# A change to a kernel

A Trainium2 kernel in Tile. Each change is traced through the code before it is run; then its result is given, and at the end why.

## The inputs

From the reference program:

~~~python
D_MODEL = 1024
BATCH = 1
SEQ = 2048
DEPTH = 1
DEC_BATCH = 8
DEC_SEQ = 16
PAST_LEN = 2048
CHUNK = 64
RET_HEADS = 4
RET_DK = 128
RET_DV = 128
RET_THETA = 10000.0
RET_W = RET_HEADS * RET_DV
SWA_HEADS = 8
SWA_KV_HEADS = 2
SWA_HD = 64
SWA_REP = SWA_HEADS // SWA_KV_HEADS
SWA_WINDOW = 128
SWA_NB = SWA_WINDOW // CHUNK
SWA_ROT_DIM = SWA_HD // 4
SWA_THETA = 500000.0
SWA_W = SWA_HEADS * SWA_HD
MIX_W = RET_W + SWA_W
D_FF = 4 * D_MODEL
PROJ_SPLITS = (RET_HEADS * RET_DK, RET_HEADS * RET_DK, RET_W, RET_W, SWA_W, SWA_KV_HEADS * SWA_HD, SWA_KV_HEADS * SWA_HD)
PROJ_OFFSETS = tuple(int(o) for o in np.cumsum(PROJ_SPLITS)[:-1])
PROJ_W = int(sum(PROJ_SPLITS))
ALPHA = (2.0 * DEPTH) ** 0.25
BETA = (8.0 * DEPTH) ** -0.25
LN_EPS = 1e-5
GN_EPS = 1e-5
NEG_INF = -1e30
kernel_name = "hybrid_retention_swa_streaming_step"
_drawn_inputs = setup_inputs
def setup_inputs(seed: int = 0) -> dict:
    key = jax.random.key(seed)
    ks = jax.random.split(key, 16)
    win = min(SWA_WINDOW, PAST_LEN)
    f32 = jnp.float32
    return {
        "x_prompt": jax.random.normal(ks[0], (BATCH, SEQ, D_MODEL), f32),
        "x_sample": jax.random.normal(ks[1], (DEC_BATCH, DEC_SEQ, D_MODEL), f32),
        "cache_swa_k": jax.random.normal(ks[2], (DEPTH, DEC_BATCH, win, SWA_KV_HEADS, SWA_HD), f32),
        "cache_swa_v": jax.random.normal(ks[3], (DEPTH, DEC_BATCH, win, SWA_KV_HEADS, SWA_HD), f32),
        "state_ret": 0.5 * jax.random.normal(ks[4], (DEPTH, DEC_BATCH, RET_HEADS, RET_DK, RET_DV), f32),
        "w_in": jax.random.normal(ks[5], (DEPTH, D_MODEL, PROJ_W), f32) * D_MODEL ** -0.5,
        "ret_gn_w": 1.0 + 0.02 * jax.random.normal(ks[6], (DEPTH, RET_W), f32),
        "swa_sinks": 0.5 * jax.random.normal(ks[7], (DEPTH, SWA_HEADS), f32),
        "w_out": jax.random.normal(ks[8], (DEPTH, MIX_W, D_MODEL), f32) * (MIX_W ** -0.5) * BETA,
        "ln1_w": 1.0 + 0.02 * jax.random.normal(ks[9], (DEPTH, D_MODEL), f32),
        "ln1_b": 0.02 * jax.random.normal(ks[10], (DEPTH, D_MODEL), f32),
        "w_up": jax.random.normal(ks[11], (DEPTH, D_MODEL, D_FF), f32) * D_MODEL ** -0.5,
        "w_down": jax.random.normal(ks[12], (DEPTH, D_FF, D_MODEL), f32) * (D_FF ** -0.5) * BETA,
        "ln2_w": 1.0 + 0.02 * jax.random.normal(ks[13], (DEPTH, D_MODEL), f32),
        "ln2_b": 0.02 * jax.random.normal(ks[14], (DEPTH, D_MODEL), f32),
    }
def setup_inputs(seed=0):
    import zlib
    import numpy as np
    out = dict(_drawn_inputs(seed))
    spreads = {}
    factors = {'ret_gn_w': 23.077,
     'swa_sinks': 64.0,
     'ln1_w': 2.733,
     'ln1_b': 2.766,
     'ln2_w': 7.536,
     'ln2_b': 7.888,
     'cache_swa_k': 2.799}
    for name, (base, spread) in spreads.items():
        noise = np.random.default_rng([zlib.crc32(name.encode()), seed]).standard_normal(out[name].shape)
        drawn = base * np.exp(spread * noise) if base else spread * noise
        out[name] = __import__('jax').numpy.asarray(drawn.astype(out[name].dtype))
    for name, factor in factors.items():
        out[name] = (out[name] * factor).astype(out[name].dtype)
    return out
~~~

## The kernel

This version passes the check below. Lines that stand in the diff are not repeated here, as marked.

~~~python
import math
from contextlib import ExitStack
import concourse.bass as bass
import concourse.tile as tile
from concourse import mybir
from concourse._compat import with_exitstack
F32 = mybir.dt.float32
F32R = mybir.dt.float32r
AF = mybir.ActivationFunctionType
ALU = mybir.AluOpType
AX = mybir.AxisListType
P = 128
DM = 1024
KT = 8
NT = 17
SAMPLE = 16
RH = 4
DK = 128
FB = 32
FG = 2
ALPHA = 2.0 ** 0.25
# ... lines 22 to 28 stand in the diff
C_BTRI = C_TRI + P
C_ID = C_BTRI + P
C_RS = C_ID + P
C_ALL = C_RS + NT * 16
def gamma_pow(h, e):
    return math.exp(math.log1p(-(2.0 ** (-5.0 - h))) * e)
class Order:
    def __init__(self):
        self.now = 0.0
        self.tasks = []
    def start(self, gen):
        t = [self.now, gen, False]
        self.tasks.append(t)
        self.step(t)
        return t
    def step(self, t):
        try:
            wait = next(t[1])
            t[0] = self.now + wait
        except StopIteration:
            t[2] = True
            self.tasks.remove(t)
    def pump(self):
        while self.tasks:
            t = min(self.tasks, key=lambda t: t[0])
            if t[0] > self.now:
                return
            self.step(t)
    def need(self, task):
        while not task[2]:
            t = min(self.tasks, key=lambda t: t[0])
            self.now = max(self.now, t[0])
            self.step(t)
@with_exitstack
def tile_layer(ctx: ExitStack, tc: tile.TileContext, A: dict, O: dict):
    nc = tc.nc
    cpool = ctx.enter_context(tc.tile_pool(name="cpool", bufs=1))
    sb = ctx.enter_context(tc.tile_pool(name="sb", bufs=1))
    psp = ctx.enter_context(tc.tile_pool(name="psp", bufs=1, space=bass.MemoryType.PSUM))
    ctx.enter_context(tc.manual_schedule(engines={mybir.EngineType.PE}))
    cnt = [0]
    ph = [""]
    pe = Order()
    def T(shape, tag, bufs, dt=F32):
        cnt[0] += 1
        return sb.tile(shape, dt, tag=tag, bufs=bufs, name=f"{tag}_{ph[0]}_{cnt[0]}")
    def act_tile():
        return T([P, KT, 384], "xT", 4, F32R)
    def w_tile():
        return T([P, DM], "w", 12, F32R)
    def raw_tile(shape):
        return T(shape, "raw", 3)
    def y_tile(shape):
        return T(shape, "y", 19)
    def u3(shape, dt=F32):
        return T(shape, "u3", 8, dt)
# ... lines 85 to 95 stand in the diff
    def mm_ps(shape):
        return bank(shape, "mm", 2)
    def ret_ps(shape):
        return bank(shape, "rt", 2)
    def swa_ps(shape):
        return bank(shape, "sw", 4)
    def matmul(out, lhsT, rhs, start, stop):
        n = 1
        for d in rhs.shape[1:]:
            n *= d
        nc.tensor.matmul(out, lhsT, rhs, start=start, stop=stop)
        pe.now += max(0.107, n * 0.422e-3) if rhs.dtype == F32R else max(0.214, n * 1.68e-3)
    def transpose(out, in_):
        nc.tensor.transpose(out, in_, ident)
        pe.now += 0.109
    cst = cpool.tile([P, C_ALL], F32, name="cst")
    ident = cst[:, C_ID:C_ID + P]
    tri = cst[:, C_TRI:C_TRI + P]
    btri = cst[:, C_BTRI:C_BTRI + P]
    smask = cst[:, C_SM:C_SM + 8]
    vec = cpool.tile([P, 16], F32, name="vec")
    gnh = cpool.tile([P, 4], F32, name="gnh")
# ... lines 118 to 124 stand in the diff
        nc.sync.dma_start(out=vec[:, 0:4], in_=A["gnw"])
        nc.sync.dma_start(out=vec[:, 4:9], in_=A["sink"])
        nc.vector.tensor_scalar_mul(gnh, vec[:, 0:4], 0.5)
        nc.vector.tensor_scalar_mul(nsink, sink, -1.0)
        nc.vector.memset(mhalf, -0.5)
    def split(dst_h, dst_l, src, l_eng):
        nc.scalar.copy(dst_h, src)
        l_eng.tensor_sub(dst_l, src, dst_h.bitcast(F32))
    def load_w(src, l_eng):
        raw = raw_tile([P, DM])
        nc.sync.dma_start(out=raw, in_=src)
        h, l = w_tile(), w_tile()
        split(h, l, raw, l_eng)
        return h, l
    def mm3(ps, lh, ll, rh, rl, first, last):
        pe.pump()
        matmul(ps, lh, rh, first, False)
        matmul(ps, lh, rl, False, False)
        matmul(ps, ll, rh, False, last)
    def rstd_of(var, eps):
        t = tiny(1)
        if isinstance(eps, float):
            nc.vector.tensor_scalar_add(t, var, eps)
        else:
            nc.vector.tensor_add(t, var, eps)
# ... lines 150 to 156 stand in the diff
        mv = tiny(2)
        nc.vector.bn_aggr(mv, st)
# ... lines 159 to 169 stand in the diff
        nc.sync.dma_start(out=b, in_=A["ln"][2 * i + 1].partition_broadcast(P))
        return w, b
    def rope_small(x, nh, t):
        c = cst[:, C_RS + 16 * t:C_RS + 16 * t + 8]
        s = cst[:, C_RS + 16 * t + 8:C_RS + 16 * t + 16]
        xv = x[:, :, 0:16].rearrange("p h (u f) -> p h u f", u=2)
        a, b = s05([P, nh, 2, 8]), s05([P, nh, 2, 8])
        nc.vector.tensor_mul(a, xv, c.unsqueeze(1).unsqueeze(1).broadcast_to([P, nh, 2, 8]))
# ... lines 178 to 193 stand in the diff
        nc.scalar.copy(kTall[:, (ti + 1) * P:(ti + 2) * P], tp)
    def sq_task(t, ps, qT):
        qs = u3([P, 8, 64])
        nc.scalar.mul(qs.rearrange("p h d -> p (h d)"), ps, 0.125)
        rope_small(qs, 8, t)
        yield 2.8
        tp = ret_ps([P, 4, P])
        for j in range(4):
# ... lines 202 to 208 stand in the diff
                continue
# ... lines 210 to 215 stand in the diff
                ps = swa_ps([P, 2, hi - lo])
# ... lines 217 to 253 stand in the diff
        for hb in range(2):
            kt = u3([P, 4, 144])
            nc.sync.dma_start(out=kt[:, :, 0:128], in_=A["ck"][4 * hb:4 * hb + 4].rearrange("b p k -> p b k"))
            ks = (ti + 1) * P + 64 * hb
            nc.vector.tensor_copy(kt[:, :, 128:144], kTall[:, ks:ks + 64].rearrange("p (b t) -> p b t", b=4))
            cv = u3([P, 4, P])
            nc.sync.dma_start(out=cv, in_=A["cv"][4 * hb:4 * hb + 4].rearrange("b k f -> k b f"))
            vn = u3([32, 4, P])
# ... lines 262 to 268 stand in the diff
                for i in range(2):
                    b = 4 * hb + 2 * pr + i
                    for g in range(2):
                        gs = slice(64 * g, 64 * g + 64)
                        matmul(ps[gs, i, :], qT[gs, 64 * b:64 * b + 64], kt[gs, 2 * pr + i, :], True, True)
                mx, nm, den, es, rec = tiny(2), tiny(2), tiny(2), tiny(2), tiny(2)
                nc.vector.tensor_reduce(mx, ps, AX.X, ALU.max)
                nc.vector.scalar_tensor_tensor(nm, mx, -1.0, nsink[:, 4:5].broadcast_to([P, 2]), ALU.mult, ALU.min)
                nc.vector.tensor_add(es, nm, sink[:, 4:5].broadcast_to([P, 2]))
                p = u3([P, 2, 160])
                nc.gpsimd.memset(p[:, :, 144:160], 0.0)
                for i in range(2):
                    nc.scalar.activation(p[:, i, 0:144], ps[:, i, :], AF.Exp, bias=nm[:, i:i + 1],
                                         accum_out=den[:, i:i + 1])
                nc.scalar.activation(es, es, AF.Exp)
                nc.vector.tensor_add(den, den, es)
                nc.vector.reciprocal(rec, den)
                for i in range(2):
                    nc.vector.tensor_scalar_mul(p[:, i, 0:144], p[:, i, 0:144], rec[:, i:i + 1])
                yield SWA_L1
                pt = swa_ps([P, 4, P])
                for i in range(2):
                    transpose(pt[:, i, :], p[:, i, 0:128])
                    transpose(pt[0:32, 2 + i, :], p[:, i, 128:160])
                pts = u3([P, 4, P])
                nc.scalar.copy(pts[:, 0:2, :], pt[:, 0:2, :])
                nc.vector.tensor_copy(pts[0:32, 2:4, :], pt[0:32, 2:4, :])
                yield 1.5
                ov = swa_ps([P, 2, P])
                for i in range(2):
                    n = 2 * pr + i
                    matmul(ov[:, i, :], cv[:, n, :], pts[:, i, :], True, False)
                    matmul(ov[:, i, :], vn[0:32, n, :], pts[0:32, 2 + i, :], False, True)
                for g in range(2):
                    gs = slice(64 * g, 64 * g + 64)
                    for i in range(2):
                        b = 4 * hb + 2 * pr + i
                        nc.vector.tensor_copy(mix[gs, :, 16 * b:16 * b + 16],
                                              ov[gs, i, 64 * g:64 * g + 64].rearrange("p (j t) -> p j t", j=4))
    def ret_task(t, h, ps, rope_t, mix):
        smp = t == SAMPLE
        col = h + (4 if smp else 0)
        r = s1([P, 2, 2, 64])
        a, b = s1([P, 2, 2, 64]), s1([P, 2, 2, 64])
        pq = ps[:, 0:256].rearrange("p (x u f) -> p x u f", x=2, u=2)
        nc.vector.tensor_mul(a, pq, rope_t[:, 0:64].unsqueeze(1).unsqueeze(1).broadcast_to([P, 2, 2, 64]))
        nc.vector.tensor_mul(b, pq, rope_t[:, 64:128].unsqueeze(1).unsqueeze(1).broadcast_to([P, 2, 2, 64]))
        v = s05([P, P])
# ... lines 317 to 323 stand in the diff
        q = r[:, 0].rearrange("p u f -> p (u f)")
        k = r[:, 1].rearrange("p u f -> p (u f)")
        vd = s05([P, P])
        nc.vector.tensor_scalar_mul(vd, v, cst[:, C_VS + col:C_VS + col + 1])
        yield RET_L0
        bk = ret_ps([P, 4, P])
        transpose(bk[:, 0, :], q)
        transpose(bk[:, 1, :], k)
        qk = a.rearrange("p x u f -> p x (u f)")
        nc.scalar.copy(qk, bk[:, 0:2, :])
        yield RET_L1
        sp, op, kv = bk[:, 2, :], bk[:, 3, :], bk[:, 0, :]
        matmul(sp, qk[:, 1, :], qk[:, 0, :], True, True)
        sm = s05([P, P])
        nc.vector.scalar_tensor_tensor(sm, sp, cst[:, C_KS + col:C_KS + col + 1], btri if smp else tri, ALU.mult, ALU.mult)
        yield RET_L2
        s = state[h]
        alone = t == 0
        matmul(op, sm, v, True, alone)
        if smp:
            for hb in range(2):
                sold = u3([P, 4, P])
                nc.sync.dma_start(out=sold, in_=A["st"][h][:, 4 * hb:4 * hb + 4, :])
                qp = u3([P, 640])
                nc.gpsimd.memset(qp, 0.0)
                nc.vector.tensor_copy(qp[:, 64 * hb:64 * hb + 576].rearrange("p (b x) -> p b x", x=144)[:, :, 0:16],
                                      qk[:, 0, 64 * hb:64 * hb + 64].rearrange("p (b x) -> p b x", x=16))
                vm = u3([P, 4, P])
                nc.vector.tensor_mul(vm, vd.unsqueeze(1).broadcast_to([P, 4, P]),
                                     smask[:, 4 * hb:4 * hb + 4].unsqueeze(2).broadcast_to([P, 4, P]))
                yield 4.0
                for i in range(4):
                    matmul(op, qp[:, P * i:P * i + P], sold[:, i, :], False, hb == 1 and i == 3)
                kvs = swa_ps([P, 512])
                matmul(kvs, k, vm.rearrange("p b e -> p (b e)"), True, True)
                sn = u3([P, 4, P])
                nc.vector.scalar_tensor_tensor(sn.rearrange("p b e -> p (b e)"), sold.rearrange("p b e -> p (b e)"),
                                               gamma_pow(h, 16), kvs, ALU.mult, ALU.add)
                nc.sync.dma_start(out=O["ret_s"][h][:, 4 * hb:4 * hb + 4, :], in_=sn)
        else:
            assert at[h] == t
            at[h] = t + 1
            if not alone:
                matmul(op, qk[:, 0, :], s, False, True)
            matmul(kv, k, vd, True, True)
            if alone:
                nc.vector.tensor_copy(s, kv)
            else:
                nc.vector.scalar_tensor_tensor(s, s, gamma_pow(h, P), kv, ALU.mult, ALU.add)
            if t == NT - 2:
                nc.sync.dma_start(out=O["ret_p"][h], in_=s)
        bs, mv = T([P, 6], "tiny12", 4), tiny(2)
# ... lines 376 to 382 stand in the diff
        transpose(bk[:, 1, :], m)
        nc.scalar.activation(mix[:, h, :], bk[:, 1, :], AF.Copy, scale=gnh[:, h:h + 1])
    def ln1_task(z, wt, bt, dst_h, dst_l):
        layer_norm(z, wt, bt)
        yield LN_L
        for i in range(2):
            tp = swa_ps([P, 4, P])
            for j in range(4):
                transpose(tp[:, j, :], z[i][:, P * j:P * j + P])
            dh, dl = dst_h[:, 4 * i:4 * i + 4, :], dst_l[:, 4 * i:4 * i + 4, :]
# ... lines 393 to 419 stand in the diff
            b, o = ti // 3, (ti % 3) * P
# ... lines 421 to 440 stand in the diff
            if ti == 0:
# ... lines 442 to 467 stand in the diff
                    mixr[ti] = y_tile([P, 4, P])
                if len(flight) == 2:
                    pe.need(flight.pop(0))
                ret_tasks[h, ti] = pe.start(ret_task(t, h, ps, rope[:, ti, :], mixr[ti]))
                flight.append(ret_tasks[h, ti])
        ph[0] = f"{gi}out"
        z = [[None, None] for _ in range(n)]
        lw, lb = load_ln(0)
        xH2 = [act_tile() for _ in range(2 * len(blocks))]
        ln_tasks = [None] * n
# ... lines 478 to 484 stand in the diff
                    pe.need(ret_tasks[h, ti])
                for half in (mixr[ti], mixs[ti]):
                    a, b = u3([P, 4, P], F32R), u3([P, 4, P], F32R)
                    split(a, b, half, nc.gpsimd)
                    mh.append(a)
                    ml.append(b)
                ps = mm_ps([P, 512])
                for kt in range(KT):
                    hw, lw_ = w[kt // 2]
# ... lines 494 to 500 stand in the diff
                if nh:
                    b, o = ti // 3, (ti % 3) * P
                    ln_tasks[ti] = pe.start(ln1_task(z[ti], lw, lb, xH2[2 * b][:, :, o:o + P], xH2[2 * b + 1][:, :, o:o + P]))
        ph[0] = f"{gi}mlp"
        lw, lb = load_ln(1)
        def up(fg):
            ws, hs = [], []
            for f in range(fg * FG, fg * FG + FG):
                ws.append(load_w(A["wup"][f], nc.gpsimd))
                hs.append((u3([P, 768], F32R), u3([P, 768], F32R)))
            order = [(i, b) for i in range(FG) for b in range(len(blocks))]
            if fg == 0:
                order = [(i, b) for b in range(len(blocks)) for i in range(FG)]
            for i, b in order:
                if fg == 0:
                    for ti in range(3 * b, 3 * b + len(blocks[b])):
                        pe.need(ln_tasks[ti])
                (wh, wl), (hh, hl) = ws[i], hs[i]
                wd = P * len(blocks[b])
                ps = swa_ps([P, wd])
# ... lines 521 to 556 stand in the diff
    c = np.zeros((P, C_ALL), np.float64)
    i = np.arange(P)
    for s in range(2):
        n = i % 16 if s else i
        L = 16 if s else P
        for h in range(RH):
            lg = np.log1p(-(2.0 ** (-5.0 - h)))
            c[:, C_KS + 4 * s + h] = np.exp(-lg * (n + 1.0)) * DK ** -0.5
            c[:, C_VS + 4 * s + h] = np.exp(lg * (L - 1.0 - n)) * DK ** -0.5
            c[:, C_E2 + 4 * s + h] = GN_EPS * np.exp(-2.0 * lg * (n + 1.0))
    c[:, C_SM:C_SM + 8] = (i[:, None] // 16) == np.arange(8)[None]
    tri = i[None, :] >= i[:, None]
    c[:, C_TRI:C_TRI + P] = tri
    c[:, C_BTRI:C_BTRI + P] = tri & ((i[None, :] // 16) == (i[:, None] // 16))
    c[:, C_ID:C_ID + P] = np.eye(P)
    pos = np.concatenate([np.arange(2048), 2048 + np.arange(P) % 16]).astype(f4)
    def angles(half, theta):
        inv = f4(theta) ** (-np.arange(half, dtype=f4) / f4(half))
        return (pos[:, None] * inv[None]).astype(np.float64)
    a = angles(8, 500000.0)
    rs = np.concatenate([np.cos(a), np.sin(a)], 1).reshape(NT, P, 16)
    c[:, C_RS:] = rs.transpose(1, 0, 2).reshape(P, NT * 16)
    a = angles(64, 10000.0)
    rope = np.concatenate([np.cos(a), np.sin(a)], 1).reshape(NT, P, P)
    return c.astype(f4), rope.astype(f4)
def kernel(**inputs):
    import numpy as np
    import concourse.bacc as _bacc
    import concourse.tile as _tile
    from concourse import mybir as _mybir
    from concourse.bass_utils import run_bass_kernel_spmd as _run
    I = {k: np.asarray(v) for k, v in inputs.items()}
    x = np.concatenate([I["x_prompt"].reshape(2048, DM), I["x_sample"].reshape(P, DM)], 0)
    xt = []
    for tiles in GROUPS:
        for b in range(0, len(tiles), 3):
            blk = tiles[b:b + 3]
            xb = x[blk[0] * P:(blk[-1] + 1) * P].T.reshape(4, 2, P, -1)
            xt.append(xb.transpose(0, 2, 1, 3).ravel())
    w_in = I["w_in"][0]
    def pieces(w, per):
        r, c = w.shape
        return w.reshape(r // (per * P), per, P, c).transpose(0, 2, 1, 3).reshape(-1, P, per * c)
    wret = np.stack([pieces(np.concatenate([w_in[:, 512 * i + P * h:512 * i + P * h + P] for i in range(4)], 1), 2)
                     for h in range(RH)])
    wsq = pieces(w_in[:, 2048:2560].reshape(DM, 2, 4, 64).transpose(0, 2, 1, 3).reshape(DM, 512), 2)
    wskv = pieces(w_in[:, 2560:2816], 4)
    w_out = I["w_out"][0]
    w_out = np.concatenate([w_out[:512], w_out[512:].reshape(2, 4, 64, DM).transpose(1, 0, 2, 3).reshape(512, DM)], 0)
    wout = np.stack([pieces(w_out[:, 512 * i:512 * i + 512], 2) for i in range(2)])
    wup = I["w_up"][0].reshape(KT, P, FB, P).transpose(2, 1, 0, 3).reshape(FB, P, DM)
    sinks = I["swa_sinks"][0]
    sink = np.concatenate([np.repeat(sinks.reshape(4, 2).T, 64, axis=0), np.repeat(sinks, 16)[:, None]], 1)
    cst, rope = _constants()
    arrays = {
        "cst": cst, "rope": rope, "xt": np.concatenate(xt), "xn": x.reshape(NT, P, DM),
        "wret": wret, "wsq": wsq, "wskv": wskv, "wout": wout, "wup": wup, "wdn": I["w_down"][0].reshape(FB, P, DM),
        "gnw": I["ret_gn_w"][0].reshape(4, P).T, "sink": sink,
        "ln": np.stack([I["ln1_w"][0], I["ln1_b"][0], I["ln2_w"][0], I["ln2_b"][0]]),
        "ck": I["cache_swa_k"][0].reshape(8, P, P).transpose(0, 2, 1), "cv": I["cache_swa_v"][0].reshape(8, P, P),
        "st": I["state_ret"][0].transpose(1, 2, 0, 3),
    }
    outs = {"y": (NT, P, DM), "swa_k_p": (P, P), "swa_v_p": (P, P), "ret_p": (4, P, P),
            "swa_k_s": (P, P), "swa_v_s": (P, P), "ret_s": (4, P, 8, P)}
    nc = _bacc.Bacc("TRN2", target_bir_lowering=False, num_devices=1)
    feeds, A, O = {}, {}, {}
    for k, a in arrays.items():
        a = np.ascontiguousarray(a)
        feeds[f"in_{k}_dram"] = a
        A[k] = nc.dram_tensor(f"in_{k}_dram", a.shape, _mybir.dt.from_np(a.dtype), kind="ExternalInput").ap()
    for k, s in outs.items():
        O[k] = nc.dram_tensor(f"out_{k}_dram", s, _mybir.dt.float32, kind="ExternalOutput").ap()
    with _tile.TileContext(nc) as tc:
        tile_layer(tc, A, O)
    res = _run(nc, [feeds], core_ids=[0]).results[0]
    R = {k: res[f"out_{k}_dram"] for k in outs}
    y = R["y"].reshape(NT * P, DM)
    return (y[:2048].reshape(1, 2048, DM), y[2048:].reshape(8, 16, DM),
            R["swa_k_p"].reshape(1, 1, P, 2, 64), R["swa_v_p"].reshape(1, 1, P, 2, 64), R["ret_p"].reshape(1, 1, 4, P, P),
            R["swa_k_s"].reshape(1, 8, 16, 2, 64), R["swa_v_s"].reshape(1, 8, 16, 2, 64),
            np.ascontiguousarray(R["ret_s"].transpose(2, 0, 1, 3)).reshape(1, 8, 4, P, P))
~~~

## The check

Each version is built for the chip and then run in the instruction-level simulator with its race detector on. The run must end, and the outputs must be finite and agree with the reference within bounds. A version can fail by a data race, a semaphore race, a deadlock, NaN or inf, wrong values, a read of memory that it has not written, or a refusal by the build. The simulator fills memory that was never written with NaN and refuses most reads of bytes that still belong to an earlier tile. Tile gives a tile its slot at its first write; tiles of one tag take their slots in the order in which the code first writes them, while other ready work may be reordered; a deadlock over slots is found when the kernel is built.

## Change 1, to the kernel above

~~~diff
--- before.py
+++ after.py
@@ -22,7 +22,7 @@
 LN_EPS = 1e-5
 GN_EPS = 1e-5
 GROUPS = [[0, 1, 2, 3, 4, 5], [6, 7, 8, 9, 10, 11], [12, 13, 14, 15, 16]]
-LAT = (5.0, 2.6, 1.2, 1.2, 3.2, 7.0)
+LAT = (6.0, 2.5, 2.8, 1.2, 1.2, 3.5, 8.0)
 C_KS, C_VS, C_E2 = 0, 8, 16
 C_SM = 24
 C_TRI = 32
@@ -85,11 +85,13 @@
     def s1(shape, dt=F32):
         return T(shape, "s1", 6, dt)
     def s05(shape):
-        return T(shape, "s05", 14)
+        return T(shape, "s05", 10)
     def tiny(n):
         return T([P, n], "tiny", 24)
-    def kv_tile(shape):
-        return T(shape, "kvln", 2)
+    def kv_tile(shape, dt=F32):
+        return T(shape, "kvln", 3, dt)
+    def xr_tile(shape):
+        return T(shape, "xr", 2)
     def bank(shape, tag, bufs):
         cnt[0] += 1
         return psp.tile(shape, F32, tag=tag, bufs=bufs, name=f"{tag}_{ph[0]}_{cnt[0]}")
@@ -118,7 +120,8 @@
     sink = vec[:, 4:9]
     nsink = cpool.tile([P, 5], F32, name="nsink")
     mhalf = cpool.tile([P, 1], F32, name="mhalf")
-    carry = cpool.tile([P, 2, P], F32, name="carry")
+    carry = cpool.tile([P, P], F32, name="carry")
+    carry_v = cpool.tile([P, 2, P], F32R, name="carry_v")
     state = [cpool.tile([P, P], F32, name=f"state{h}") for h in range(RH)]
     def load_constants():
         nc.sync.dma_start(out=cst, in_=A["cst"])
@@ -150,7 +153,7 @@
         r = tiny(1)
         nc.gpsimd.tensor_tensor(r, t, mhalf, ALU.pow)
         return r
-    def layer_norm(zs, wt, bt):
+    def layer_norm(zs, wt, bt, quick=False):
         st = T([P, 2, 6], "tiny12", 4)
         for i in range(2):
             nc.vector.bn_stats(st[:, i, :], zs[i])
@@ -159,11 +162,15 @@
         r = rstd_of(mv[:, 1:2], LN_EPS)
         nc.vector.scalar_tensor_tensor(zs[0], zs[0], mv[:, 0:1], wt[:, 0:512], ALU.subtract, ALU.mult)
         nc.vector.scalar_tensor_tensor(zs[0], zs[0], r, bt[:, 0:512], ALU.mult, ALU.add)
+        if quick:
+            nc.vector.scalar_tensor_tensor(zs[1], zs[1], mv[:, 0:1], wt[:, 512:1024], ALU.subtract, ALU.mult)
+            nc.vector.scalar_tensor_tensor(zs[1], zs[1], r, bt[:, 512:1024], ALU.mult, ALU.add)
+            return
         nb = tiny(1)
         nc.vector.scalar_tensor_tensor(nb, mv[:, 0:1], -1.0, r, ALU.mult, ALU.mult)
         nc.scalar.activation(zs[1], zs[1], AF.Identity, scale=r, bias=nb)
         nc.gpsimd.tensor_mul(zs[1], zs[1], wt[:, 512:1024])
-        nc.vector.tensor_add(zs[1], zs[1], bt[:, 512:1024])
+        nc.gpsimd.tensor_add(zs[1], zs[1], bt[:, 512:1024])
     def load_ln(i):
         w, b = kv_tile([P, DM]), kv_tile([P, DM])
         nc.sync.dma_start(out=w, in_=A["ln"][2 * i].partition_broadcast(P))
@@ -178,16 +185,20 @@
         nc.vector.tensor_mul(b, xv, s.unsqueeze(1).unsqueeze(1).broadcast_to([P, nh, 2, 8]))
         nc.vector.tensor_sub(xv[:, :, 0, :], a[:, :, 0, :], b[:, :, 1, :])
         nc.vector.tensor_add(xv[:, :, 1, :], a[:, :, 1, :], b[:, :, 0, :])
-    def kv_task(t, ti, ps, kTall, vall):
+    def kv_task(t, ti, ps, kTall, vh, vl):
         kr = s05([P, 2, 64])
         krf = kr.rearrange("p g d -> p (g d)")
         nc.scalar.copy(krf, ps[:, 0:P])
-        nc.scalar.copy(vall[:, ti + 1, :], ps[:, P:2 * P])
+        nc.scalar.copy(vh[:, ti + 1, :], ps[:, P:2 * P])
+        nc.vector.tensor_sub(vl[:, ti + 1, :], ps[:, P:2 * P], vh[:, ti + 1, :].bitcast(F32))
+        if t >= NT - 2:
+            v = v_last[t]
+            nc.scalar.copy(v, ps[:, P:2 * P])
         rope_small(kr, 2, t)
         if t >= NT - 2:
             nm = "p" if t == NT - 2 else "s"
             nc.sync.dma_start(out=O["swa_k_" + nm], in_=krf)
-            nc.sync.dma_start(out=O["swa_v_" + nm], in_=vall[:, ti + 1, :])
+            nc.sync.dma_start(out=O["swa_v_" + nm], in_=v)
         yield 2.5
         tp = ret_ps([P, P])
         transpose(tp, krf)
@@ -202,7 +213,7 @@
             transpose(tp[:, j, :], qs[:, 2 * j:2 * j + 2, :].rearrange("p h d -> p (h d)"))
         nb = 8 if t == SAMPLE else 2
         nc.scalar.copy(qT.rearrange("p (c j t) -> p c j t", c=nb, j=4), tp.rearrange("p j (c t) -> p c j t", c=nb))
-    def swa_task(g, tiles, sq_tasks, qTs, kTall, vall, mixs):
+    def swa_task(g, tiles, sq_tasks, qTs, kTall, vh, vl, mixs):
         gs = slice(64 * g, 64 * g + 64)
         for ti, t in enumerate(tiles):
             if t == SAMPLE:
@@ -210,6 +221,11 @@
             while not sq_tasks[ti] or not sq_tasks[ti][2]:
                 yield 1.0
             qT = qTs[ti]
+            p = u3([P, 2, 384])
+            if t == 0:
+                nc.gpsimd.memset(p[:, :, 192:256], 0.0)
+            mx, nm, den, es, rec = tiny(4), tiny(4), tiny(4), tiny(4), tiny(4)
+            pss = []
             for c in range(2):
                 lo = 0 if t > 0 else 128
                 lo, hi = (max(lo, 64), 256) if c else (lo, 192)
@@ -217,37 +233,55 @@
                 for hp in range(2):
                     matmul(ps[:, hp, :], qT[gs, 256 * c + 128 * hp:256 * c + 128 * hp + 128],
                            kTall[gs, ti * P + lo:ti * P + hi], True, True)
-                mx, nm, den, es, rec = tiny(2), tiny(2), tiny(2), tiny(2), tiny(2)
-                nc.vector.tensor_reduce(mx, ps, AX.X, ALU.max)
-                p = u3([P, 2, 256])
-                if c == 0:
-                    nc.gpsimd.memset(p[:, :, 192:256], 0.0)
-                elif t > 0:
-                    nc.gpsimd.memset(p[:, :, 0:64], 0.0)
-                nc.vector.scalar_tensor_tensor(nm, mx, -1.0, nsink[:, 2 * g:2 * g + 2], ALU.mult, ALU.min)
-                nc.vector.tensor_add(es, nm, sink[:, 2 * g:2 * g + 2])
+                nc.vector.tensor_reduce(mx[:, 2 * c:2 * c + 2], ps, AX.X, ALU.max)
+                pss.append((ps, slice(lo + 128 * c, hi + 128 * c)))
+            v4 = lambda x: x.rearrange("p (c h) -> p c h", c=2)
+            nc.vector.scalar_tensor_tensor(v4(nm), v4(mx), -1.0, nsink[:, 2 * g:2 * g + 2].unsqueeze(1).broadcast_to([P, 2, 2]),
+                                           ALU.mult, ALU.min)
+            nc.vector.tensor_add(v4(es), v4(nm), sink[:, 2 * g:2 * g + 2].unsqueeze(1).broadcast_to([P, 2, 2]))
+            for c in range(2):
+                ps, sl = pss[c]
                 for hp in range(2):
-                    nc.scalar.activation(p[:, hp, lo:hi], ps[:, hp, :], AF.Exp, bias=nm[:, hp:hp + 1],
-                                         accum_out=den[:, hp:hp + 1])
-                nc.scalar.activation(es, es, AF.Exp)
-                nc.vector.tensor_add(den, den, es)
-                nc.vector.reciprocal(rec, den)
+                    i = 2 * c + hp
+                    nc.scalar.activation(p[:, hp, sl], ps[:, hp, :], AF.Exp, bias=nm[:, i:i + 1], accum_out=den[:, i:i + 1])
+            nc.scalar.activation(es, es, AF.Exp)
+            nc.vector.tensor_add(den, den, es)
+            nc.vector.reciprocal(rec, den)
+            for c in range(2):
+                sl = pss[c][1]
                 for hp in range(2):
-                    nc.vector.tensor_scalar_mul(p[:, hp, lo:hi], p[:, hp, lo:hi], rec[:, hp:hp + 1])
-                yield SWA_L1
-                w0 = 0 if t > 0 else 1
-                pt = swa_ps([P, 2, 2, P])
-                for w in range(w0, 2):
+                    i = 2 * c + hp
+                    nc.vector.tensor_scalar_mul(p[:, hp, sl], p[:, hp, sl], rec[:, i:i + 1])
+            yield SWA_L1
+            ph_, pl_ = u3([P, 3, 2 * P], F32R), u3([P, 3, 2 * P], F32R)
+            for i0, i1 in ((0, 2), (2, 3)):
+                if t == 0:
+                    i0 = max(i0, 1)
+                pt = swa_ps([P, i1 - i0, 2, P])
+                for i in range(i0, i1):
                     for hp in range(2):
-                        transpose(pt[:, w, hp, :], p[:, hp, 128 * w:128 * w + 128])
-                pts = u3([P, 2, 2 * P])
-                nc.scalar.copy(pts[:, w0:2, :], pt[:, w0:2].rearrange("p w h r -> p w (h r)"))
-                yield 1.5
-                pv = swa_ps([P, 256])
-                for w in range(w0, 2):
-                    matmul(pv[gs, :], vall[:, ti + w, gs], pts[:, w, :], w == w0, w == 1)
-                nc.vector.tensor_copy(mixs[ti][gs, :, 64 * c:64 * c + 64], pv[gs, :].rearrange("p (j t) -> p j t", j=4))
-    def swa_sample_task(ti, sq_tasks, qTs, kTall, vall, mix):
+                        transpose(pt[:, i - i0, hp, :], p[:, hp, 128 * i:128 * i + 128])
+                src = pt.rearrange("p i h r -> p i (h r)")
+                nc.scalar.copy(ph_[:, i0:i1, :], src)
+                nc.vector.tensor_sub(pl_[:, i0:i1, :], src, ph_[:, i0:i1, :].bitcast(F32))
+            yield SWA_L2
+            pv = swa_ps([P, 2, 256])
+            lo, hi = slice(0, 64), slice(64, 128)
+            parts = [[(slice(0, P), ti, 0), (lo, ti + 1, 1)], [(hi, ti, 1), (slice(0, P), ti + 1, 2)]]
+            if t == 0:
+                parts = [parts[0][1:], parts[1][1:]]
+            for c in range(2):
+                for n, (ks, slot, i) in enumerate(parts[c]):
+                    last = n == len(parts[c]) - 1
+                    matmul(pv[:, c, :], vh[ks, slot, :], ph_[ks, i, :], n == 0, False)
+                    matmul(pv[:, c, :], vl[ks, slot, :], ph_[ks, i, :], False, False)
+                    matmul(pv[:, c, :], vh[ks, slot, :], pl_[ks, i, :], False, last)
+                dst, src = mixs[ti][gs, :, 64 * c:64 * c + 64], pv[gs, c, :].rearrange("p (j t) -> p j t", j=4)
+                if c:
+                    nc.scalar.copy(dst, src)
+                else:
+                    nc.vector.tensor_copy(dst, src)
+    def swa_sample_task(ti, sq_tasks, qTs, kTall, mix):
         while not sq_tasks[ti] or not sq_tasks[ti][2]:
             yield 1.0
         qT = qTs[ti]
@@ -262,7 +296,7 @@
             nc.gpsimd.memset(vn, 0.0)
             for i in range(4):
                 b = 4 * hb + i
-                nc.sync.dma_start(out=vn[0:16, i, :], in_=vall[16 * b:16 * b + 16, ti + 1, :])
+                nc.sync.dma_start(out=vn[0:16, i, :], in_=v_last[SAMPLE][16 * b:16 * b + 16, :])
             yield 4.0
             for pr in range(2):
                 ps = swa_ps([P, 2, 144])
@@ -317,7 +351,7 @@
         nc.scalar.copy(v, ps[:, 256:384])
         th = s05([P, P])
         nc.scalar.activation(th, ps[:, 384:512], AF.Tanh, scale=0.5)
-        gt = s05([P, P])
+        gt = th
         nc.vector.scalar_tensor_tensor(gt, th, 1.0, ps[:, 384:512], ALU.add, ALU.mult)
         nc.vector.tensor_sub(r[:, :, 0, :], a[:, :, 0, :], b[:, :, 1, :])
         nc.gpsimd.tensor_add(r[:, :, 1, :], a[:, :, 1, :], b[:, :, 0, :])
@@ -376,7 +410,7 @@
         nc.vector.bn_stats(bs, op)
         nc.vector.bn_aggr(mv, bs)
         rs = rstd_of(mv[:, 1:2], cst[:, C_E2 + col:C_E2 + col + 1])
-        m = s05([P, P])
+        m = sm
         nc.vector.scalar_tensor_tensor(m, op, mv[:, 0:1], gt, ALU.subtract, ALU.mult)
         nc.vector.tensor_scalar_mul(m, m, rs)
         yield RET_L3
@@ -393,27 +427,30 @@
             nc.scalar.copy(dh, tp)
             nc.vector.tensor_sub(dl, tp, dh.bitcast(F32))
     at = [0] * RH
-    SWA_L1, RET_L0, RET_L1, RET_L2, RET_L3, LN_L = LAT
-    xoff = 0
+    v_last = {t: cpool.tile([P, P], F32, name=f"v_last{t}") for t in (NT - 2, SAMPLE)}
+    SWA_L1, SWA_L2, RET_L0, RET_L1, RET_L2, RET_L3, LN_L = LAT
+    def load_group(gi):
+        ph[0] = f"{gi}x"
+        xs, wkv = [], None
+        for bi in range((len(GROUPS[gi]) + 2) // 3):
+            w = P * len(GROUPS[gi][3 * bi:3 * bi + 3])
+            off = GROUPS[gi][3 * bi] * P * DM
+            h, l = act_tile(), act_tile()
+            for p in range(4):
+                raw = raw_tile([P, 2, w])
+                src = A["xt"][off + 2 * P * w * p:off + 2 * P * w * (p + 1)]
+                nc.sync.dma_start(out=raw, in_=src.rearrange("(p k t) -> p k t", p=P, k=2))
+                split(h[:, 2 * p:2 * p + 2, 0:w], l[:, 2 * p:2 * p + 2, 0:w], raw, nc.gpsimd if p % 2 and gi else nc.vector)
+                if p == 0 and not bi:
+                    wkv = [load_w(A["wskv"][i], nc.gpsimd if gi else nc.vector) for i in range(2)]
+            xs.append((h, l))
+        return xs, wkv
+    nxt = load_group(0)
+    load_constants()
     for gi, tiles in enumerate(GROUPS):
         n = len(tiles)
         blocks = [tiles[i:i + 3] for i in range(0, n, 3)]
-        ph[0] = f"{gi}x"
-        xH, xL = [], []
-        for blk in blocks:
-            w = P * len(blk)
-            h, l = act_tile(), act_tile()
-            for p in range(4):
-                raw = raw_tile([P, 2, w])
-                nc.sync.dma_start(out=raw, in_=A["xt"][xoff:xoff + 2 * P * w].rearrange("(p k t) -> p k t", p=P, k=2))
-                xoff += 2 * P * w
-                split(h[:, 2 * p:2 * p + 2, 0:w], l[:, 2 * p:2 * p + 2, 0:w], raw, nc.vector)
-                if gi == 0 and p == 0 and not xH:
-                    wkv = [load_w(A["wskv"][i], nc.vector) for i in range(2)]
-            xH.append(h)
-            xL.append(l)
-        if gi == 0:
-            load_constants()
+        xs, wkv = nxt
         def proj(ti, w, width):
             per = DM // width
             ps = mm_ps([P, width])
@@ -421,20 +458,21 @@
             for kt in range(KT):
                 hw, lw = w[kt // per]
                 c = (kt % per) * width
-                mm3(ps, xH[b][:, kt, o:o + P], xL[b][:, kt, o:o + P], hw[:, c:c + width], lw[:, c:c + width],
+                mm3(ps, xs[b][0][:, kt, o:o + P], xs[b][1][:, kt, o:o + P], hw[:, c:c + width], lw[:, c:c + width],
                     kt == 0, kt == KT - 1)
             return ps
         ph[0] = f"{gi}kv"
-        kTall, vall = kv_tile([P, 7 * P]), kv_tile([P, 7, P])
+        kTall = kv_tile([P, 7 * P])
+        vh, vl = kv_tile([P, 7, P], F32R), kv_tile([P, 7, P], F32R)
         if gi:
-            wkv = [load_w(A["wskv"][p], nc.vector) for p in range(2)]
-            nc.gpsimd.tensor_copy(kTall[:, 0:P], carry[:, 0, :])
-            nc.gpsimd.tensor_copy(vall[:, 0, :], carry[:, 1, :])
-        kv_tasks = [pe.start(kv_task(t, ti, proj(ti, wkv, 256), kTall, vall)) for ti, t in enumerate(tiles)]
+            nc.gpsimd.tensor_copy(kTall[:, 0:P], carry)
+            nc.scalar.copy(vh[:, 0, :], carry_v[:, 0, :].bitcast(F32))
+            nc.scalar.copy(vl[:, 0, :], carry_v[:, 1, :].bitcast(F32))
+        kv_tasks = [pe.start(kv_task(t, ti, proj(ti, wkv, 256), kTall, vh, vl)) for ti, t in enumerate(tiles)]
         ph[0] = f"{gi}sq"
         mixr = [None] * n
         mixs, qTs, sq_tasks = [None] * n, [None] * n, [None] * n
-        w = [load_w(A["wsq"][p], nc.vector) for p in range(4)]
+        w = [load_w(A["wsq"][p], nc.vector if p < 2 and not gi else nc.gpsimd) for p in range(4)]
         swa_tasks = []
         for ti, t in enumerate(tiles):
             ps = proj(ti, w, 512)
@@ -442,26 +480,27 @@
                 for k in kv_tasks:
                     pe.need(k)
                 if gi < len(GROUPS) - 1:
-                    nc.gpsimd.tensor_copy(carry[:, 0, :], kTall[:, n * P:n * P + P])
-                    nc.gpsimd.tensor_copy(carry[:, 1, :], vall[:, n, :])
+                    nc.gpsimd.tensor_copy(carry, kTall[:, n * P:n * P + P])
+                    nc.scalar.copy(carry_v[:, 0, :], vh[:, n, :].bitcast(F32))
+                    nc.scalar.copy(carry_v[:, 1, :], vl[:, n, :].bitcast(F32))
             qTs[ti] = y_tile([P, 512])
             mixs[ti] = y_tile([P, 4, P])
             sq_tasks[ti] = pe.start(sq_task(t, ps, qTs[ti]))
             if ti == 1:
-                swa_tasks = [pe.start(swa_task(g, tiles, sq_tasks, qTs, kTall, vall, mixs)) for g in range(2)]
+                swa_tasks = [pe.start(swa_task(g, tiles, sq_tasks, qTs, kTall, vh, vl, mixs)) for g in range(2)]
         ph[0] = f"{gi}ret"
         rope = T([P, 6, P], "rope", 1)
         nc.sync.dma_start(out=rope[:, 0:n, :], in_=A["rope"][tiles[0]:tiles[0] + n].rearrange("t p c -> p t c"))
         ret_tasks = {}
         flight = []
         for h in range(RH):
-            w = [load_w(A["wret"][h, p], nc.vector) for p in range(4)]
+            w = [load_w(A["wret"][h, p], nc.gpsimd) for p in range(4)]
             if h == 2:
                 for t in swa_tasks:
                     pe.need(t)
                 if SAMPLE in tiles:
                     ti = tiles.index(SAMPLE)
-                    swa_tasks.append(pe.start(swa_sample_task(ti, sq_tasks, qTs, kTall, vall, mixs[ti])))
+                    swa_tasks.append(pe.start(swa_sample_task(ti, sq_tasks, qTs, kTall, mixs[ti])))
             for ti, t in enumerate(tiles):
                 ps = proj(ti, w, 512)
                 if h == 0:
@@ -478,7 +517,7 @@
         for t in swa_tasks:
             pe.need(t)
         for nh in range(2):
-            w = [load_w(A["wout"][nh, p], nc.vector) for p in range(4)]
+            w = [load_w(A["wout"][nh, p], nc.gpsimd) for p in range(4)]
             for ti, t in enumerate(tiles):
                 mh, ml = [], []
                 for h in range(RH):
@@ -494,7 +533,7 @@
                     o = (kt % 2) * 512
                     mm3(ps, mh[kt // 4][:, kt % 4, :], ml[kt // 4][:, kt % 4, :], hw[:, o:o + 512], lw_[:, o:o + 512],
                         kt == 0, kt == KT - 1)
-                xr = T([P, 512], "xr", 2)
+                xr = xr_tile([P, 512])
                 nc.sync.dma_start(out=xr, in_=A["xn"][t][:, 512 * nh:512 * nh + 512])
                 z[ti][nh] = y_tile([P, 512])
                 nc.vector.scalar_tensor_tensor(z[ti][nh], xr, ALPHA, ps, ALU.mult, ALU.add)
@@ -521,36 +560,40 @@
                 for kt in range(KT):
                     xh, xl = xH2[2 * b][:, kt, 0:wd], xH2[2 * b + 1][:, kt, 0:wd]
                     mm3(ps, wh[:, P * kt:P * kt + P], wl[:, P * kt:P * kt + P], xh, xl, kt == 0, kt == KT - 1)
-                r, sq = s1([P, wd]), s1([P, wd])
-                nc.scalar.activation(r, ps, AF.Relu)
-                nc.vector.tensor_mul(sq, r, r)
+                sq = xr_tile([P, wd])
+                nc.scalar.activation(sq, ps, AF.Relu)
+                nc.vector.tensor_mul(sq, sq, sq)
                 sl = slice(384 * b, 384 * b + wd)
                 split(hh[:, sl], hl[:, sl], sq, nc.vector)
             return hs
-        def down(fg, hs):
-            wd = [load_w(A["wdn"][f], nc.gpsimd) for f in range(fg * FG, fg * FG + FG)]
+        def down(f0, hs, last):
+            wd = [load_w(A["wdn"][f0 + i], nc.gpsimd) for i in range(len(hs))]
             for ti, t in enumerate(tiles):
                 for nh in range(2):
                     ps = mm_ps([P, 512]) if nh else ret_ps([P, 512])
                     for i, (hh, hl) in enumerate(hs):
                         ts = slice(P * ti, P * ti + P)
                         ns = slice(512 * nh, 512 * nh + 512)
-                        mm3(ps, hh[:, ts], hl[:, ts], wd[i][0][:, ns], wd[i][1][:, ns], i == 0, i == FG - 1)
+                        mm3(ps, hh[:, ts], hl[:, ts], wd[i][0][:, ns], wd[i][1][:, ns], i == 0, i == len(hs) - 1)
                     y = z[ti][nh]
-                    if fg == 0:
+                    if f0 == 0:
                         nc.vector.scalar_tensor_tensor(y, y, ALPHA, ps, ALU.mult, ALU.add)
                     else:
                         nc.vector.tensor_add(y, y, ps)
-                if fg == FB // FG - 1:
-                    layer_norm(z[ti], lw, lb)
+                if last:
+                    layer_norm(z[ti], lw, lb, t == SAMPLE)
                     for nh in range(2):
                         nc.sync.dma_start(out=O["y"][t][:, 512 * nh:512 * nh + 512], in_=z[ti][nh])
-        prev = up(0)
-        for fg in range(FB // FG):
-            cur = prev
-            if fg + 1 < FB // FG:
-                prev = up(fg + 1)
-            down(fg, cur)
+        NG = FB // FG
+        hs = [up(0)]
+        for fg in range(NG - 2):
+            hs.append(up(fg + 1))
+            down(fg * FG, hs[fg], False)
+        hs.append(up(NG - 1))
+        if gi + 1 < len(GROUPS):
+            nxt = load_group(gi + 1)
+            ph[0] = f"{gi}mlp"
+        down((NG - 2) * FG, hs[NG - 2] + hs[NG - 1], True)
 def _constants():
     import numpy as np
     f4 = np.float32
~~~

### Trace

1. The diff in its order:
   - `LAT` grows to seven values, and `SWA_L2` is new.
   - Tag `s05` goes from 14 to 10 slots, `kvln` from 2 to 3, and `xr` is wrapped as `xr_tile`.
   - `carry` becomes [P,P]; `carry_v` [P,2,P] in F32R is new.
   - `layer_norm` gains `quick`; one add moves to GpSimd.
   - `kv_task` writes `vh`/`vl` and `v_last[t]`.
   - `swa_task` joins both chunks: one `p` [P,2,384], split `ph_`/`pl_`, and one bank `pv` [P,2,256].
   - The sample task reads `v_last[SAMPLE]`.
   - `ret_task` aliases `gt = th` and `m = sm`.
   - `v_last` adds two cpool tiles; `load_group` prefetches x and wkv.
   - Several weight splits move to GpSimd.
   - `up` squares in `xr` instead of `s1`.
   - The last `down` takes four f blocks.

2. Who writes `v_last` before it is read? At t = 15 and t = 16, `nc.scalar.copy(v, ps[:, P:2 * P])` writes it before the DMA to `swa_v_*` and before the sample task starts at h = 2. The dict is bound before any task runs. Closed.

3. Do `vh` and `vl` have every slot that is read? Slots ti+1 come from `kv_task`; slot 0 comes from `carry_v` when gi > 0. At t = 0, `parts[0][1:]` and `parts[1][1:]` touch only slot 1. `carry_v` is filled from slot n = 6 in groups 0 and 1, after all kv tasks are needed. Every byte has a writer.

4. Is all of `p` written? For t > 0, c = 0 fills columns 0:192 and c = 1 fills 192:384, since lo = 64, hi = 256 shift by 128. For t = 0, c = 0 gives 128:192 and c = 1 gives lo = 128, hence 256:384; the memset fills 192:256. Transposes at t = 0 use i = 1 and 2, columns 128:384. Covered.

5. Block placement: i = 0 is keys 0:128 of c = 0. For i = 1, columns 128:192 are keys 128:192 of c = 0, rows 0:64 of slot ti+1. Columns 192:256 are keys 64:128 of c = 1, rows 64:128 of slot ti. For i = 2 they are keys 128:256, slot ti+1. `parts` names exactly these, so the values agree.

6. PSUM banks: `mm` 2, `rt` 2, `sw` 4 make 8. A `swa_task` holds two score banks until its exps, then two `pt`, then one `pv`; nothing from `sw` stays live over its yields. The largest tile is 512 fp32, one bank. The count fits.

7. `pv` for t > 0: c = 0 ends with three matmuls contracting rows 0:64, and c = 1 begins with three contracting rows 64:128, both into the one bank and all its quadrants. The Trainium skill's PSUM page says different row tiles may not write one bank at the same time, and queue order does not cover that pair. `for c in range(2)` puts the evacuation of the c = 0 half, `nc.vector.tensor_copy(dst, src)`, between them, besides their weight loads. By the Tile page, Tile serializes any same-bank pair of two engines within a tensor, so for every t > 0 the copy waits for the c = 0 matmuls and the c = 1 matmuls wait for the copy. Closed.

8. Slots of `u3` (8): a suspended swa task holds at most two (`ph_`, `pl_`) and a running one three, plus a `qs`; that is 6. Sample tasks hold at most 5 + 3 or 4 + 4 = 8, as their u3 tiles are unchanged. MLP `hs` holds 2 × 4 = 8, also for the joined last `down`. No cycle.

9. Slots of `s05` (10): a retention task keeps `v`, `th`, `vd`, `sm`, four, and `flight` allows two, so 8. In place, `gt` reads `th` and writes it at the same index, and `m` overwrites `sm` after its matmul. Enough.

10. Slots of `w` (12): prefetched wkv holds 4 and the last `down` loads 4 × 2 = 8, total 12. `up(NG-1)`'s four are finished on PE by then. `xT`: the next four tiles follow the last read of `xH2`. `kvln`: `lw`, `lb` take slots of the group's finished K and V tiles; `load_ln(1)` comes after every `layer_norm` of `ln1_task` has been traced. No slot cycle appears.

11. Space. Changes in bytes per partition: `kvln` +4096; `s05` −4 × 512 = −2048; `s1` loses its [P,384] users, so 6 × (1536 − 1024) = −3072; carry pair 512 + 1024 − 1024 = +512; `v_last` +1024. Net +512. The maximum of `u3` stays 3072 and that of `xr` stays 2048.

12. The total is near the limit, so it is added up:
   - `xT` 4 × 12288 = 49152
   - `w` 12 × 4096 = 49152
   - `raw` 3 × 4096 = 12288
   - `y` 19 × 2048 = 38912
   - `u3` 8 × 3072 = 24576
   - `s1` 6 × 1024 = 6144
   - `s05` 10 × 512 = 5120
   - `kvln` 3 × 4096 = 12288
   - `xr` 4096
   - `rope` 3072
   - `tiny` 24 × 32 = 768
   - `tiny12` 4 × 64 = 256

   The `sb` pool sums to 205824.

13. cpool: C_ALL = 32 + 3 × 128 + 272 = 688, so `cst` is 2752; `vec` 64; `gnh`, `nsink`, `mhalf` 32 each with padding; `carry` 512; `carry_v` 1024; `state` 2048; `v_last` 1024. Sum 7520. All together: 213344.

14. The limit: the Trainium skill's SBUF page gives 224 KiB less 16 KiB of descriptor scratch, about 208 KiB, or 212992. The new version stands 352 bytes above. The passing code counts 213344 − 512 = 212832, which is 160 below, so the same sum agrees with its passing. Could padding alone decide? Without the 32-byte rounding, `tiny` would be 384, `tiny12` 192 and the three small constants 40, giving 212840, which fits. Tile pads SBUF tiles to 32 bytes per partition, so the rounded sum is the one to use.

15. Operands: GpSimd works only on SBUF in `tensor_add(zs[1], ...)` and the weight splits; F32R tiles read by ACT or DVE are bitcast. Legal.

16. Weighing: the overrun is met when pools are laid out, on every schedule and before any instruction runs. The forecast is a refusal by the build for lack of SBUF, with the narrow 352-byte margin as the main doubt.

Verdict before the run: the build refuses it (chance of passing: 30 in 100).

### Result

The version was refused by the build.

~~~text
ValueError: Not enough space for pool "sb" with 201 kb per partition, max_allocated=0 in MemoryType.SB. There was 200.5 kb per partition left
  Pool allocated at kernel.py:66
  line 673, in kernel: tile_layer(tc, A, O)
~~~

## Trying a fix

Step 14 found this fault: 201 kb is its `sb` sum of 205824 bytes. The 200.5 kb left, as printed, puts the shortage near 512 bytes, not 352. One slot of `s05` supplies exactly that and restores the passing version's total; two retention tasks hold only eight.

~~~diff
--- before.py
+++ after.py
@@ -86,5 +86,5 @@
         return T(shape, "s1", 6, dt)
     def s05(shape):
-        return T(shape, "s05", 10)
+        return T(shape, "s05", 9)
     def tiny(n):
         return T([P, n], "tiny", 24)
~~~

Nine slots of 512 bytes bring `sb` to 205312 bytes, or 200.5 kb, and the sum over both pools to 212832, which the passing version also had. The fit may be exact. Slots stay sufficient: two retention tasks hold `v`, `th`, `vd` and `sm`, eight in all, and a third starts only after `pe.need`. The larger doubt is a fault that the refusal hid: slot cycles around the prefetch. Chance of passing: 66 in 100.

The patched version passed the check.

The run confirms that one `s05` slot less lets the pools fit, and that nine slots bring no slot deadlock and, in the simulator, no race or wrong value; the patched version was not run on a chip. The patch cures the fault for the check by a real saving. It gives up one spare slot and leaves the rest of the change whole.

## Why change 1 failed

The deciding rule is that a pool must fit in what the pools before it leave; it comes from the message. `cpool`, taken first, holds 7520 bytes, so the reported remainder, if the printed 200.5 kb is exact, gives a budget of 212832, not the rounded 212992.

The passing kernel's pools sum to 5984 + 206848 = 212832. It was protected only by that fit, likely exact, which leaves no room for the change's net growth of 512.

On a chip. The build refuses this version, so no program exists and nothing reaches a chip.

The trace in hindsight. Steps 11 to 14 decided it; the sums of steps 11 and 12 hold.

Step 14 is false in "352 bytes above" and "160 below". It used 212992, the rounded figure of the Trainium skill's SBUF page. With the remainder that the message reports, read as exact, the limit is 212832: 512 above, and 0 below for the old kernel. By that limit its "which fits" for the unpadded 212840 is false too, since that is 8 above. Step 16 repeats the "352-byte margin". The result settles the padding doubt of step 14: unpadded, `sb` would be 205376 and would not read as 201 kb.

Step 7's row-tile pair was not run in the refused version. The patched version has the same `pv` lines, and its simulator run passed.

To carry over. When a change trades slots between tags and adds constant tiles in a nearly full SBUF, sum every pool with padding and compare the new total with the passing kernel's. A total no larger than that fits; a larger one fits only if the passing kernel left room, and the usable budget can be slightly below the rounded 208 KiB.
